# Order of the value-page loads, the first gate-weight blocks and the paged-softmax exponentials between the mixer loop and the output gates

A Trainium2 kernel in raw Bass, reviewed for correctness before it was run.

## The reference

~~~python
import math
import jax, jax.numpy as jnp
from jax import lax
import numpy as np
D_MODEL = 1024
BATCH = 1
SEQ = 512
DEPTH = 2
DEC_BATCH = 8
DEC_SEQ = 1
PAST_LEN = 1024
PAGE_SIZE = 128
DN_HEADS = 4
DN_DK = 128
DN_DV = 128
DN_CONV = 4
DN_CHUNK = 64
DA_HEADS = 4
DA_DH = 64
DA_DV = 2 * DA_DH
FFN_DIM = ((8 * D_MODEL // 3 + 127) // 128) * 128
PLE_DIM = 256
Q_BLOCK = 128
RMS_EPS = 1e-6
DN_QK = DN_HEADS * DN_DK
DN_V = DN_HEADS * DN_DV
DN_CONV_CH = 2 * DN_QK + DN_V
DA_QK = DA_HEADS * 2 * DA_DH
DA_V = DA_HEADS * DA_DV
IN_WIDTHS = (DN_CONV_CH, DN_V, DN_HEADS, DN_HEADS, DA_QK, DA_QK, DA_V, D_MODEL, D_MODEL)
D_IN = DN_CONV_CH + DN_V + 2 * DN_HEADS + 2 * DA_QK + DA_V + 2 * D_MODEL
kernel_name = "hybrid_deltanet_diffattn_macaron_step"
def rmsnorm(x, g):
    xf = x.astype(jnp.float32)
    y = xf * lax.rsqrt(jnp.mean(xf * xf, axis=-1, keepdims=True) + RMS_EPS)
    return (y * g.astype(jnp.float32)).astype(x.dtype)
def l2norm(x):
    xf = x.astype(jnp.float32)
    return xf * lax.rsqrt(jnp.sum(xf * xf, axis=-1, keepdims=True) + 1e-6)
def swiglu(h, w1, w3, w2):
    return (jax.nn.silu(h @ w1) * (h @ w3)) @ w2
def split_in(u):
    idx, acc = [], 0
    for w_ in IN_WIDTHS[:-1]:
        acc += w_
        idx.append(acc)
    return jnp.split(u, idx, axis=-1)
def causal_conv(u, buf, w):
    T = u.shape[1]
    full = jnp.concatenate([buf.astype(u.dtype), u], axis=1)
    out = full[:, 0:T] * w[0]
    for j in range(1, DN_CONV):
        out = out + full[:, j:j + T] * w[j]
    return jax.nn.silu(out), full[:, -(DN_CONV - 1):]
def delta_chunked(q, k, v, g, beta, s0):
    B, T, H, DK = q.shape
    DV = v.shape[-1]
    C = DN_CHUNK
    N = T // C
    def blk(a):
        a = a.reshape((B, N, C, H) + a.shape[3:])
        return a.transpose((1, 0, 3, 2) + tuple(range(4, a.ndim)))
    q, k, v, g, beta = blk(q), blk(k), blk(v), blk(g), blk(beta)
    gc = jnp.cumsum(g, axis=-1)
    idx = jnp.arange(C)
    incl = idx[:, None] >= idx[None, :]
    strict = idx[:, None] > idx[None, :]
    diff = gc[..., :, None] - gc[..., None, :]
    L = jnp.where(incl, jnp.exp(jnp.where(incl, diff, 0.0)), 0.0)
    kb = k * beta[..., None]
    A = jnp.where(strict, jnp.einsum('nbhid,nbhjd->nbhij', kb, k) * L, 0.0)
    M = A + jnp.eye(C, dtype=A.dtype)
    rhs = jnp.concatenate([v * beta[..., None], kb * jnp.exp(gc)[..., None]], axis=-1)
    X = lax.linalg.triangular_solve(M, rhs, left_side=True, lower=True, unit_diagonal=True)
    val, kcd = X[..., :DV], X[..., DV:]
    attn = jnp.einsum('nbhid,nbhjd->nbhij', q, k) * L
    qd = q * jnp.exp(gc)[..., None]
    kd = k * jnp.exp(gc[..., -1:] - gc)[..., None]
    dl = jnp.exp(gc[..., -1])
    def step(S, xs):
        qd_c, kd_c, val_c, kcd_c, attn_c, dl_c = xs
        v_new = val_c - jnp.einsum('bhck,bhkv->bhcv', kcd_c, S)
        o = jnp.einsum('bhck,bhkv->bhcv', qd_c, S) + jnp.einsum('bhij,bhjv->bhiv', attn_c, v_new)
        S = S * dl_c[..., None, None] + jnp.einsum('bhck,bhcv->bhkv', kd_c, v_new)
        return S, o
    S, o = lax.scan(step, s0, (qd, kd, val, kcd, attn, dl))
    o = o.transpose(1, 0, 3, 2, 4).reshape(B, T, H, DV)
    return o, S
def delta_recurrent(q, k, v, g, beta, s0):
    def step(S, xs):
        q_t, k_t, v_t, g_t, b_t = xs
        S = S * jnp.exp(g_t)[..., None, None]
        u = v_t - jnp.einsum('bhk,bhkv->bhv', k_t, S)
        S = S + jnp.einsum('bhk,bhv->bhkv', k_t * b_t[..., None], u)
        o = jnp.einsum('bhk,bhkv->bhv', q_t, S)
        return S, o
    xs = tuple(jnp.moveaxis(a, 1, 0) for a in (q, k, v, g, beta))
    S, o = lax.scan(step, s0, xs)
    return jnp.moveaxis(o, 0, 1), S
def gated_delta_branch(qkv_raw, z, b_raw, a_raw, conv_buf, s0, w_conv, a_log, dt_bias, g_norm, chunked):
    B, T, _ = qkv_raw.shape
    qkv, new_buf = causal_conv(qkv_raw, conv_buf, w_conv)
    q, k, v = jnp.split(qkv, [DN_QK, 2 * DN_QK], axis=-1)
    q = l2norm(q.reshape(B, T, DN_HEADS, DN_DK)) * (DN_DK ** -0.5)
    k = l2norm(k.reshape(B, T, DN_HEADS, DN_DK))
    v = v.reshape(B, T, DN_HEADS, DN_DV).astype(jnp.float32)
    beta = jax.nn.sigmoid(b_raw.astype(jnp.float32))
    g = -jnp.exp(a_log.astype(jnp.float32)) * jax.nn.softplus(a_raw.astype(jnp.float32) + dt_bias.astype(jnp.float32))
    s0 = s0.astype(jnp.float32)
    if chunked:
        o, S = delta_chunked(q, k, v, g, beta, s0)
    else:
        o, S = delta_recurrent(q, k, v, g, beta, s0)
    o = rmsnorm(o, g_norm) * jax.nn.silu(z.reshape(B, T, DN_HEADS, DN_DV).astype(jnp.float32))
    return o.reshape(B, T, DN_V).astype(qkv_raw.dtype), S, new_buf
def alibi_slopes(n):
    return 2.0 ** (-8.0 * jnp.arange(1, n + 1, dtype=jnp.float32) / n)
def diff_attend(q, k, v, q_pos, k_pos, lam):
    scale = DA_DH ** -0.5
    q1, q2 = q[..., :DA_DH], q[..., DA_DH:]
    k1, k2 = k[..., :DA_DH], k[..., DA_DH:]
    dist = (q_pos[:, None] - k_pos[None, :]).astype(jnp.float32)
    slopes = alibi_slopes(DA_HEADS)
    bias = jnp.where(dist >= 0, -slopes[:, None, None] * dist, -jnp.inf)
    s1 = jnp.einsum('bqhd,bkhd->bhqk', q1, k1).astype(jnp.float32) * scale + bias
    s2 = jnp.einsum('bqhd,bkhd->bhqk', q2, k2).astype(jnp.float32) * scale + bias
    attn = jax.nn.softmax(s1, axis=-1) - lam * jax.nn.softmax(s2, axis=-1)
    return jnp.einsum('bhqk,bkhv->bqhv', attn, v.astype(jnp.float32))
def diff_attn_prompt(q, k, v, lam):
    B, T = q.shape[:2]
    nb = T // Q_BLOCK
    qb = q.reshape(B, nb, Q_BLOCK, DA_HEADS, 2 * DA_DH).transpose(1, 0, 2, 3, 4)
    k_pos = jnp.arange(T)
    def one(args):
        q_i, i = args
        q_pos = i * Q_BLOCK + jnp.arange(Q_BLOCK)
        return diff_attend(q_i, k, v, q_pos, k_pos, lam)
    o = lax.map(one, (qb, jnp.arange(nb)))
    return o.transpose(1, 0, 2, 3, 4).reshape(B, T, DA_HEADS, DA_DV)
def diff_attn_sample(q, k_new, v_new, cache_k_l, cache_v_l, page_table, lam):
    DB, T = q.shape[:2]
    past_k = cache_k_l[page_table].reshape(DB, -1, DA_HEADS, 2 * DA_DH)
    past_v = cache_v_l[page_table].reshape(DB, -1, DA_HEADS, DA_DV)
    past_len = past_k.shape[1]
    k_all = jnp.concatenate([past_k, k_new.astype(past_k.dtype)], axis=1)
    v_all = jnp.concatenate([past_v, v_new.astype(past_v.dtype)], axis=1)
    q_pos = past_len + jnp.arange(T)
    k_pos = jnp.arange(past_len + T)
    return diff_attend(q, k_all, v_all, q_pos, k_pos, lam)
def decoder_layer(x, ple, w, layer_idx, conv_buf, s0, cache_k_l, cache_v_l, page_table, is_prompt):
    B, T, _ = x.shape
    h = rmsnorm(x, w['norm_ffn1'])
    x = x + 0.5 * swiglu(h, w['ffn1_w1'], w['ffn1_w3'], w['ffn1_w2'])
    h = rmsnorm(x, w['norm_mix'])
    u = h @ w['w_in']
    dn_qkv, dn_z, dn_b, dn_a, da_q, da_k, da_v, gate_a, gate_b = split_in(u)
    ya, s_new, buf_new = gated_delta_branch(dn_qkv, dn_z, dn_b, dn_a, conv_buf, s0, w['dn_conv_w'],
                                            w['dn_a_log'], w['dn_dt_bias'], w['dn_norm'], is_prompt)
    da_q = da_q.reshape(B, T, DA_HEADS, 2 * DA_DH)
    da_k = da_k.reshape(B, T, DA_HEADS, 2 * DA_DH)
    da_v = da_v.reshape(B, T, DA_HEADS, DA_DV)
    lam_init = 0.8 - 0.6 * math.exp(-0.3 * layer_idx)
    lam = (jnp.exp(jnp.sum(w['lq1'].astype(jnp.float32) * w['lk1'].astype(jnp.float32)))
           - jnp.exp(jnp.sum(w['lq2'].astype(jnp.float32) * w['lk2'].astype(jnp.float32))) + lam_init)
    if is_prompt:
        o = diff_attn_prompt(da_q, da_k, da_v, lam)
    else:
        o = diff_attn_sample(da_q, da_k, da_v, cache_k_l, cache_v_l, page_table, lam)
    yb = (rmsnorm(o, w['da_norm']) * (1.0 - lam_init)).reshape(B, T, DA_V).astype(x.dtype)
    m = jax.nn.sigmoid(gate_a) * (ya @ w['w_a']) + jax.nn.sigmoid(gate_b) * (yb @ w['w_b'])
    x = x + m @ w['w_o']
    h = rmsnorm(x, w['norm_ffn2'])
    x = x + 0.5 * swiglu(h, w['ffn2_w1'], w['ffn2_w3'], w['ffn2_w2'])
    gate = jax.nn.sigmoid(rmsnorm(x, w['norm_ple']) @ w['w_ple_gate'])
    x = x + gate * (ple.astype(x.dtype) @ w['w_ple'])
    return x, da_k, da_v, s_new, buf_new
def setup_inputs(seed: int = 0) -> dict:
    key = jax.random.key(seed)
    ks = iter(jax.random.split(key, 48))
    def nrm(shape, s):
        return jax.random.normal(next(ks), shape, jnp.float32) * s
    def gain(shape):
        return 1.0 + nrm(shape, 0.02)
    n_pages = PAST_LEN // PAGE_SIZE
    used = DEC_BATCH * n_pages
    n_pool = used + (used + 3) // 4
    page_table = jax.random.permutation(next(ks), n_pool)[:used].reshape(DEC_BATCH, n_pages).astype(jnp.int32)
    dt = jnp.exp(jax.random.uniform(next(ks), (DEPTH, DN_HEADS), jnp.float32, math.log(1e-3), math.log(1e-1)))
    dt_bias = dt + jnp.log(-jnp.expm1(-dt))
    a_log = jnp.log(jax.random.uniform(next(ks), (DEPTH, DN_HEADS), jnp.float32, 1.0, 16.0))
    return {
        "x_prompt": nrm((BATCH, SEQ, D_MODEL), 1.0),
        "x_sample": nrm((DEC_BATCH, DEC_SEQ, D_MODEL), 1.0),
        "cache_k": nrm((DEPTH, n_pool, PAGE_SIZE, DA_HEADS, 2 * DA_DH), 1.0),
        "cache_v": nrm((DEPTH, n_pool, PAGE_SIZE, DA_HEADS, DA_DV), 1.0),
        "state_delta": nrm((DEPTH, DEC_BATCH, DN_HEADS, DN_DK, DN_DV), 0.5),
        "state_conv": nrm((DEPTH, DEC_BATCH, DN_CONV - 1, DN_CONV_CH), 1.0),
        "page_table": page_table,
        "p_prompt": nrm((DEPTH, BATCH, SEQ, PLE_DIM), 1.0),
        "p_sample": nrm((DEPTH, DEC_BATCH, DEC_SEQ, PLE_DIM), 1.0),
        "norm_ffn1": gain((DEPTH, D_MODEL)),
        "ffn1_w1": nrm((DEPTH, D_MODEL, FFN_DIM), D_MODEL ** -0.5),
        "ffn1_w3": nrm((DEPTH, D_MODEL, FFN_DIM), D_MODEL ** -0.5),
        "ffn1_w2": nrm((DEPTH, FFN_DIM, D_MODEL), FFN_DIM ** -0.5),
        "norm_mix": gain((DEPTH, D_MODEL)),
        "w_in": nrm((DEPTH, D_MODEL, D_IN), D_MODEL ** -0.5),
        "dn_conv_w": nrm((DEPTH, DN_CONV, DN_CONV_CH), 0.5),
        "dn_a_log": a_log,
        "dn_dt_bias": dt_bias,
        "dn_norm": gain((DEPTH, DN_DV)),
        "da_lambda_q1": nrm((DEPTH, DA_DH), 0.1),
        "da_lambda_k1": nrm((DEPTH, DA_DH), 0.1),
        "da_lambda_q2": nrm((DEPTH, DA_DH), 0.1),
        "da_lambda_k2": nrm((DEPTH, DA_DH), 0.1),
        "da_norm": gain((DEPTH, DA_DV)),
        "w_a": nrm((DEPTH, DN_V, D_MODEL), DN_V ** -0.5),
        "w_b": nrm((DEPTH, DA_V, D_MODEL), DA_V ** -0.5),
        "w_o": nrm((DEPTH, D_MODEL, D_MODEL), D_MODEL ** -0.5),
        "norm_ffn2": gain((DEPTH, D_MODEL)),
        "ffn2_w1": nrm((DEPTH, D_MODEL, FFN_DIM), D_MODEL ** -0.5),
        "ffn2_w3": nrm((DEPTH, D_MODEL, FFN_DIM), D_MODEL ** -0.5),
        "ffn2_w2": nrm((DEPTH, FFN_DIM, D_MODEL), FFN_DIM ** -0.5),
        "norm_ple": gain((DEPTH, D_MODEL)),
        "w_ple_gate": nrm((DEPTH, D_MODEL, D_MODEL), D_MODEL ** -0.5),
        "w_ple": nrm((DEPTH, PLE_DIM, D_MODEL), PLE_DIM ** -0.5),
        "norm_final": gain((D_MODEL,)),
    }
def reference(x_prompt, x_sample, cache_k, cache_v, state_delta, state_conv, page_table, p_prompt, p_sample,
              norm_ffn1, ffn1_w1, ffn1_w3, ffn1_w2, norm_mix, w_in, dn_conv_w, dn_a_log, dn_dt_bias, dn_norm,
              da_lambda_q1, da_lambda_k1, da_lambda_q2, da_lambda_k2, da_norm, w_a, w_b, w_o,
              norm_ffn2, ffn2_w1, ffn2_w3, ffn2_w2, norm_ple, w_ple_gate, w_ple, norm_final):
    xp, xs = x_prompt, x_sample
    kp, vp, sp, cp = [], [], [], []
    ksm, vsm, ssm, csm = [], [], [], []
    for i in range(DEPTH):
        w = dict(norm_ffn1=norm_ffn1[i], ffn1_w1=ffn1_w1[i], ffn1_w3=ffn1_w3[i], ffn1_w2=ffn1_w2[i],
                 norm_mix=norm_mix[i], w_in=w_in[i], dn_conv_w=dn_conv_w[i], dn_a_log=dn_a_log[i],
                 dn_dt_bias=dn_dt_bias[i], dn_norm=dn_norm[i], lq1=da_lambda_q1[i], lk1=da_lambda_k1[i],
                 lq2=da_lambda_q2[i], lk2=da_lambda_k2[i], da_norm=da_norm[i], w_a=w_a[i], w_b=w_b[i],
                 w_o=w_o[i], norm_ffn2=norm_ffn2[i], ffn2_w1=ffn2_w1[i], ffn2_w3=ffn2_w3[i],
                 ffn2_w2=ffn2_w2[i], norm_ple=norm_ple[i], w_ple_gate=w_ple_gate[i], w_ple=w_ple[i])
        B = xp.shape[0]
        zero_buf = jnp.zeros((B, DN_CONV - 1, DN_CONV_CH), xp.dtype)
        zero_s = jnp.zeros((B, DN_HEADS, DN_DK, DN_DV), jnp.float32)
        xp, k_i, v_i, s_i, c_i = decoder_layer(xp, p_prompt[i], w, i, zero_buf, zero_s,
                                               None, None, None, True)
        kp.append(k_i); vp.append(v_i); sp.append(s_i); cp.append(c_i)
        xs, k_i, v_i, s_i, c_i = decoder_layer(xs, p_sample[i], w, i, state_conv[i], state_delta[i],
                                               cache_k[i], cache_v[i], page_table, False)
        ksm.append(k_i); vsm.append(v_i); ssm.append(s_i); csm.append(c_i)
    y_prompt = rmsnorm(xp, norm_final)
    y_sample = rmsnorm(xs, norm_final)
    return (y_prompt, y_sample,
            jnp.stack(kp), jnp.stack(vp), jnp.stack(sp), jnp.stack(cp),
            jnp.stack(ksm), jnp.stack(vsm), jnp.stack(ssm), jnp.stack(csm))
_drawn_inputs = setup_inputs
def setup_inputs(seed=0):
    import zlib
    import numpy as np
    out = dict(_drawn_inputs(seed))
    spreads = {}
    factors = {'norm_ffn1': 3.883,
     'dn_norm': 30.659,
     'da_lambda_k1': 3.523,
     'da_norm': 23.132,
     'norm_ffn2': 6.247,
     'norm_ple': 64.0,
     'norm_final': 8.032}
    for name, (base, spread) in spreads.items():
        noise = np.random.default_rng([zlib.crc32(name.encode()), seed]).standard_normal(out[name].shape)
        drawn = base * np.exp(spread * noise) if base else spread * noise
        out[name] = __import__('jax').numpy.asarray(drawn.astype(out[name].dtype))
    for name, factor in factors.items():
        out[name] = (out[name] * factor).astype(out[name].dtype)
    return out
~~~

## The kernel before

This version deadlocked:

~~~text
DeadlockException: Deadlock detected!
simulate(): machine quiescent with 12 timeline(s) still parked — deadlock:
  core 0 I-3386: parked on DeviceAcquire { device: Engine { engine: PE, component: WAIT_STAGE }, role: OTHER, parts: DeviceParts { mask: 65535, mode: 0 } }
  core 0 I-3386: parked on SemWait { wait: SyncWait { sync_type: semaphore, id: 160, ant_name: Some("q_act"), wait_mode: sem_ge_reg, wait_value: None, wait_reg: Some("PE_tmp_2870") }, receive_overhead_ns: 29 }
  core 0 I-3388: parked on DeviceAcquire { device: Engine { engine: PE, component: WAIT_STAGE }, role: OTHER, parts: DeviceParts { mask: 65535, mode: 0 } }
  core 0 I-5507: parked on SemWait { wait: SyncWait { sync_type: semaphore, id: 100, ant_name: Some("raw_ready0"), wait_mode: sem_ge_reg, wait_value: None, wait_reg: Some("Activation_tmp_5504") }, receive_overhead_ns: 8 }
  core 0 I-5509: parked on DeviceAcquire { device: Engine { engine: Activation, component: WAIT_STAGE }, role: OTHER, parts: DeviceParts { mask: 65535, mode: 0 } }
  core 0 I-6342: parked on SemWait { wait: SyncWait { sync_type: semaphore, id: 102, ant_name: Some("hi_done"), wait_mode: sem_ge_reg, wait_value: None, wait_reg: Some("Pool_tmp_6339") }, receive_overhead_ns: 35 }
  core 0 I-6344: parked on DeviceAcquire { device: Engine { engine: Pool, component: WAIT_STAGE }, role: OTHER, parts: DeviceParts { mask: 65535, mode: 0 } }
[cut]
~~~

Parts that the change does not touch are left out, as marked.

~~~python
import math
from contextlib import ExitStack
import numpy as np
import concourse.bass as bass
from concourse import mybir
ALU = mybir.AluOpType
ACT = mybir.ActivationFunctionType
AXX = mybir.AxisListType.X
F32 = mybir.dt.float32
R32 = mybir.dt.float32r
I32 = mybir.dt.int32
P = 128
D = 1024
KD = D // P
SEQ = 512
NSEQ = 8
T = SEQ + NSEQ
HT = T // 2
DEPTH = 2
H = 4
FF = 2816
KF = FF // P
PLE = 256
PAGE = 128
NPAGE = 8
PAST = PAGE * NPAGE
CONV = 4
NCONV = 12
HD = 64
EPS = 1e-6
IN_Z = 1536
IN_BA = 2048
IN_Q = 2056
IN_GA = 3592
IN_GB = 4616
U_CONV, U_Z, U_Q, U_K, U_V, NU = 0, 12, 16, 20, 24, 28
SCALE = HD ** -0.5
NEG = -1.0e30
C_ID, C_ONE, C_SLOPE, C_LI, C_OML, C_EPS, NCC = 0, 128, 256, 260, 262, 264, 266
LV = 7
M_INCL, M_STRICT, M_UP, M_LOW0, M_LVT, M_HALF, M_DIST = 0, 128, 256, 384, 512, 512 + 128 * LV, 768 + 128 * LV
M_PAST = M_DIST + 512
NCM = M_PAST + NPAGE * H
# ... lines 44 to 55 left out
def mixer_constants():
# ... lines 57 to 69 left out
    c[:, M_DIST:M_DIST + SEQ] = np.where(x <= i, x - i, NEG)
    for g in range(NPAGE):
        for h in range(H):
            slope = 2.0 ** (-8.0 * (h + 1) / H) / SCALE
            c[:, M_PAST + g * H + h] = -slope * (PAST - g * PAGE - np.arange(P))
    return c
class Track:
    def __init__(self, sem, steps, iters, bias):
        self.sem, self.steps, self.iters, self.bias = sem, steps, iters, bias
    def at(self, step, layer, i=0):
        n = len(self.steps)
        return layer * (self.iters * n) + i * n + (self.bias + self.steps.index(step) + 1)
    def begin(self, layer, i=0):
        n = len(self.steps)
        return layer * (self.iters * n) + i * n + self.bias
def hybrid_trunk(nc, A, O):
    ctx = ExitStack()
    with ctx:
        base = [(nc.sbuf_base + 31) // 32 * 32]
        def at(name, shape, dt, offset):
            return nc.alloc_sbuf_tensor_at(name, shape, dt, offset=offset)
        def size(shape):
            return (int(np.prod(shape[1:])) * 4 + 31) // 32 * 32
        class Region:
            def __init__(self, start):
                self.at = start
            def sb(self, name, shape, dt=F32):
                t = at(name, shape, dt, self.at)
                self.at += size(shape)
                return t
        top = Region(base[0])
        sb = top.sb
        X = sb("X", [P, KD, T])
# ... lines 103 to 109 left out
        CC = sb("CC", [P, NCC])
        R = sb("R", [P, T])
# ... lines 112 to 116 left out
        nlam = sb("nlam", [P, 1])
        pages = sb("pages", [1, NSEQ * NPAGE], I32)
        PT = sb("PT", [P, 2, T])
        PTl = at("PTl", [P, 2, T], R32, top.at - size([P, 2, T]))
# ... lines 121 to 130 left out
        U = mix.sb("U", [P, NU, T])
        cm_at = mix.at
        CM = mix.sb("CM", [P, NCM])
# ... lines 134 to 145 left out
        BA = s0.sb("BA", [2 * H, T])
# ... lines 147 to 186 left out
        aq = f.sb("aq", [P, H, NSEQ])
        Sall = f.sb("Sall", [P, NSEQ, NPAGE, 2 * H])
        own = f.sb("own", [P, 2, H, NSEQ])
        ms, eo, ls = (f.sb(n, [P, NSEQ, 2 * H]) for n in ("ms", "eo", "ls"))
        po = f.sb("po", [P, NSEQ, H])
        Pc = f.sb("Pc", [P, NSEQ, NPAGE, H])
        cm64 = f.sb("cm64", [64, 1])
        dg64 = f.sb("dg64", [64, 64])
        ucol, ocol = f.sb("ucol", [P, H]), f.sb("ocol", [P, H])
        assert f.at <= end, (f.at, end)
        vr = Region(scr_at)
        vp = [vr.sb(f"vp{n}", [P, 4, SEQ]) for n in range(2)]
        assert vr.at <= d.at
        Yh = at("Yh", [P, KD, T], R32, g_at)
# ... lines 201 to 219 left out
        ps = ctx.enter_context(nc.psum_tensor("ps", [P, 8, 512], F32))
# ... lines 221 to 223 left out
        def sem(name):
            return ctx.enter_context(nc.semaphore(name))
        NB = 118
        NE = 102
        NH = 32
        FREE = 2
# ... lines 230 to 244 left out
        NORMS = 4
        def stand(eng, name):
            eng.sem_inc(passed[name], 1)
        def pair(b):
# ... lines 249 to 261 left out
        k_load = [sem(f"k_load{n}") for n in range(2)]
        v_load = [sem(f"v_load{n}") for n in range(2)]
        kfree = sem("kfree")
        fin, fin_pe, fin_dve = sem("fin"), sem("fin_pe"), sem("fin_dve")
        t_pe = track("t_pe", "ba tok gcum sab tails states")
# ... lines 267 to 285 left out
        v_pool = track("v_pool", "half0", NSEQ)
        v_dve = track("v_dve", "half1 sum", NSEQ, bias=1)
        v_pe = track("v_pe", "o", NSEQ, bias=1)
        n_act = track("n_act", "z sq0 sq1 rt0 rt1 h0 h1", 4)
        n_pe = track("n_pe", "sum0 sum1", 4)
# ... lines 291 to 293 left out
        p_pe = track("p_pe", "t")
        p_act = track("p_act", "hi")
        p_dve = track("p_dve", "t lo")
        e_act = track("e_act", "s", 4)
# ... lines 298 to 300 left out
        def _(sp_):
# ... lines 302 to 316 left out
            sp_.dma_start(row[0:1, 10:18], A["dn_dt_bias"].rearrange("(o l) h -> o (l h)", o=1)).then_inc(loads, 16)
            sp_.dma_start(pages[:, :], A["page_table"].rearrange("(o s) g -> o (s g)", o=1)).then_inc(loads, 16)
            def slot(L, n, p):
                sp_.wait_ge(split_done, L * NB + (n + 1))
# ... lines 321 to 340 left out
                        src = w2[L, hf * 11 * P:(hf + 1) * 11 * P, :].rearrange("(k p) c -> p k c", p=P)
                        for a0, a1 in ((0, 6), (6, 11)):
                            load(j % 2, (a0, a1), P, src[:, a0:a1, bass.ds(i * 256 + m * P, P)])
            def proj(L, nb, n, c0):
                with sp_.Fori(0, n) as i:
                    for p in range(2):
                        block8(L, nb + 2 * i + p, p, A["w_in"], i * 512 + (c0 + 256 * p))
            with sp_.Fori(0, DEPTH) as L:
                ffn(L, 0, A["ffn1_w1"], A["ffn1_w3"], A["ffn1_w2"])
                sp_.wait_ge(evac, L * NE + (FREE + 30))
                sp_.dma_start(CM[:, :], A["const_mix"]).then_inc(cm_load, 16)
                sp_.dma_start(wba[:, :, :], A["w_in"][L].rearrange("(k p) c -> p k c", p=P)[:, :, IN_BA:IN_BA + P]
                              ).then_inc(ba_load, 16)
                proj(L, 38, 3, 0)
                proj(L, 44, 1, IN_Z)
                proj(L, 46, 3, IN_Q)
                sp_.wait_ge(t_dve.sem, t_dve.at("bt", L))
                sp_.dma_start(scin[:, :], A["state_conv"][L].rearrange("s j c -> (s j) c")).then_inc(sc_load, 16)
                sp_.wait_ge(t_act.sem, t_act.at("tailtok", L))
                sp_.dma_start(O["conv_prompt"][L, 0], tailtok[0:3, :]).then_inc(tail_out, 16)
                sp_.dma_start(O["conv_sample"][L, :, 2, :], tailtok[3:11, :]).then_inc(tail_out, 16)
                sp_.dma_start(O["conv_sample"][L, :, 0:2, :], A["state_conv"][L, :, 1:3, :]).then_inc(tail_out, 16)
                sp_.wait_ge(q_dve.sem, q_dve.at("cols", L))
                stand(sp_, "sp")
                with sp_.Fori(0, H) as c:
                    for j in range(2):
                        s = 2 * c + j
                        sp_.wait_ge(k_dve.sem, k_dve.begin(L, s))
                        sp_.dma_start(st[:, :, :], A["state_delta"][L, bass.ds(s, 1)].rearrange("o h k v -> k (o h) v")
                                      ).then_inc(st_load, 16)
                        for half in range(2):
                            sp_.wait_ge(kfree, L * 16 + s * 2 + (half + 1))
                            for g in range(4):
                                pg = sp_.value_load(pages[0:1, bass.ds(s * NPAGE + (half * 4 + g), 1)],
                                                    min_val=0, max_val=A["cache_k"].shape[1] - 1)
                                sp_.dma_start(kp[half][:, g, :],
                                              A["cache_k"][L, bass.ds(pg, 1)].rearrange("o k h c -> k (o h c)")
                                              ).then_inc(k_load[half], 16)
                        if j == 0:
                            sp_.wait_ge(a_act.sem, a_act.at("tok", L, c))
                            for n, (o, t) in enumerate((("k", ktok), ("v", vtok))):
                                sp_.dma_start(O[o + "_prompt"][L, 0, :, bass.ds(c, 1), :].rearrange("(t p) o c -> p t (o c)", p=P),
                                              t[:, :, :]).then_inc(tok_out, 16)
                                sp_.dma_start(O[o + "_sample"][L, :, 0, bass.ds(c, 1), :].rearrange("s o c -> s (o c)"),
                                              stok[:, n, :]).then_inc(tok_out, 16)
                        sp_.wait_ge(k_dve.sem, k_dve.at("st", L, s))
                        sp_.dma_start(O["delta_sample"][L, bass.ds(s, 1)].rearrange("o h k v -> k (o h) v"), stn[:, :, :]
                                      ).then_inc(st_out, 16)
                sp_.wait_ge(d_dve.sem, d_dve.at("state", L, 3))
                sp_.dma_start(O["delta_prompt"][L, 0].rearrange("h k v -> k h v"), S[:, :, :]).then_inc(s_out, 16)
                with sp_.Fori(0, NSEQ) as s:
                    for half in range(2):
                        if half:
                            sp_.wait_ge(v_dve.sem, v_dve.begin(L, s))
                        else:
                            sp_.wait_ge(v_pe.sem, v_pe.begin(L, s))
                        for g in range(4):
                            pg = sp_.value_load(pages[0:1, bass.ds(s * NPAGE + (half * 4 + g), 1)],
                                                min_val=0, max_val=A["cache_v"].shape[1] - 1)
                            sp_.dma_start(vp[half][:, g, :],
                                          A["cache_v"][L, bass.ds(pg, 1)].rearrange("o k h c -> k (o h c)")
                                          ).then_inc(v_load[half], 16)
                sp_.wait_ge(kfree, L * 16 + (16 + 2))
                sp_.wait_ge(a_dve.sem, a_dve.at("out", L, 3))
                sp_.wait_ge(st_out, L * (NSEQ * 16) + (NSEQ * 16 + 16))
                sp_.wait_ge(tok_out, L * (H * 64) + (H * 64 + 64))
                block8(L, 52, 0, A["w_in"], IN_GA)
                block8(L, 53, 1, A["w_in"], IN_GB)
                sp_.wait_ge(n_dve.sem, n_dve.at("l1", L, 3))
                sp_.dma_start(ptok[:, 0:4, :], A["p_prompt"][L, 0].rearrange("(t p) f -> p t f", p=P)).then_inc(p_load, 16)
                sp_.dma_start(ptok[0:NSEQ, 4, :], A["p_sample"][L, :, 0, :]).then_inc(p_load, 16)
                def pair2(i, n, first=False):
                    if not first:
                        block8(L, n, 0, A["w_in"], i * 256 + IN_GA)
                        block8(L, n + 1, 1, A["w_in"], i * 256 + IN_GB)
                    block8(L, n + 2, 0, A["w_a"], i * 256, k=4)
                    block8(L, n + 3, 1, A["w_b"], i * 256, k=4)
                pair2(0, 52, first=True)
                with sp_.Fori(1, 4) as i:
                    pair2(i, 4 * i + 52)
                with sp_.Fori(0, 2) as i:
                    for p in range(2):
                        block8(L, 68 + 2 * i + p, p, A["w_o"], i * 512 + 256 * p)
                ffn(L, 72, A["ffn2_w1"], A["ffn2_w3"], A["ffn2_w2"])
                with sp_.Fori(0, 4) as i:
                    block8(L, 110 + 2 * i, 0, A["w_ple_gate"], i * 256)
                    block8(L, 111 + 2 * i, 1, A["w_ple"], i * 256, k=2)
            sp_.wait_ge(fin, 1)
            sp_.dma_start(O["y_prompt"][0].rearrange("(t p) f -> p t f", p=P), ytok[:, 0:4, :]).then_inc(outs, 16)
            sp_.dma_start(O["y_sample"][:, 0, :], ytok[0:NSEQ, 4, :]).then_inc(outs, 16)
            sp_.wait_ge(outs, 32)
            sp_.wait_ge(tail_out, DEPTH * 48)
            sp_.wait_ge(s_out, DEPTH * 16)
            sp_.wait_ge(tok_out, (DEPTH * H + 1) * 64)
            sp_.wait_ge(st_out, (DEPTH * NSEQ + 1) * 16)
        def eq(x):
            return x.unsqueeze(2).broadcast_to([x.shape[0], x.shape[1], P])
        def heads(x):
            return x.unsqueeze(1).broadcast_to([P, H, P])
        def bank4(b):
            return ps[:, b, :].rearrange("p (h c) -> p h c", h=H)
        @block.tensor
        def _(pe):
            def product(slot, cols, ks, ms, rh, rl, bank, starts=True, stops=True, before=None, after=None, k0=0):
                for k in range(ks):
                    if before:
                        before(k)
                    for m in range(ms):
                        o = k * cols + m * P
                        h, l = whi[:, slot, o:o + P], wlo[:, slot, o:o + P]
                        for n, (w, x) in enumerate(((h, rh), (h, rl), (l, rh))):
                            for c in range(2):
                                last = nc.tensor.matmul(ps[:, bank + 2 * m + c, 0:HT], w,
                                                        x[:, k0 + k, c * HT:(c + 1) * HT],
                                                        start=starts and k == 0 and n == 0,
                                                        stop=stops and k == ks - 1 and n == 2)
                last.then_inc(block_done, 1)
            def split_ready(L, n):
                pe.wait_ge(split_done, L * NB + n + (FREE + 1))
# ... lines 460 to 463 left out
            def block8(L, n, u, p, nj, k=KD, rh=Hh, rl=Hl, first=False, k0=0):
                split_ready(L, n)
                banks_ready(L, u)
                if p == 1 and nj is not None:
                    pe.wait_ge(rt_ready, L * NORMS + (nj + 1))
                product(p, 256, k, 2, rh, rl, 4 * p, before=h_wait(L, nj) if first else None, k0=k0)
            def norm_sum(L, nj):
                pe.wait_ge(acc_ready, L * NH + KD * (nj + 1))
# ... lines 472 to 502 left out
            with pe.Fori(0, DEPTH) as L:
# ... lines 504 to 521 left out
                pe.wait_ge(t_dve.sem, t_dve.at("ba", L))
                stand(pe, "pe")
                for t in range(4):
                    tr(ps[:, 2, t * 8:t * 8 + 8], BA[:, t * P:(t + 1) * P], 8)
# ... lines 526 to 537 left out
                pe.wait_ge(sc_load, L * 16 + 16)
                stand(pe, "pe")
                for c in range(NCONV):
                    last = tr(ps[:, 0, c * 24:(c + 1) * 24], scin[:, c * P:(c + 1) * P], 24)
# ... lines 542 to 556 left out
                with pe.Fori(0, 4) as c:
# ... lines 558 to 598 left out
                    def state_cols(s):
                        pe.wait_ge(st_load, L * (NSEQ * 16) + s * 16 + 16)
                        pe.wait_ge(k_act.sem, k_act.begin(L, s))
                        for h in range(H):
                            last = nc.tensor.matmul(ps[:, 7, 2 * h:2 * h + 2], st[:, h, :],
# ... lines 604 to 614 left out
                    def invert_low(l):
                        dve(f"u{l - 1}" if l > 1 else "at")
                        each(3, ATl, Ti).then_inc(d_pe.sem, 1)
                    dve("diag")
# ... lines 619 to 667 left out
                pe.wait_ge(q_dve.sem, q_dve.at("max", L))
                stand(pe, "pe")
                tr(ps[0:64, 4, 0:P], ms[:, :, :].rearrange("p s m -> p (s m)")).then_inc(q_pe.sem, 1)
                pe.wait_ge(q_dve.sem, q_dve.at("col", L))
# ... lines 672 to 675 left out
                with pe.Fori(0, NSEQ) as s:
                    pe.wait_ge(v_dve.sem, v_dve.at("sum", L, s))
                    for h in range(H):
                        for g in range(2):
                            last = nc.tensor.matmul(ps[:, 7, bass.ds(s + h * NSEQ, 1)], vp[0][:, g, h * P:(h + 1) * P],
                                                    CC[:, C_ONE:C_ONE + 1], start=g == 0, stop=g == 1)
                    last.then_inc(v_pe.sem, 1)
                with pe.Fori(0, H) as i:
                    for p in range(2):
# ... lines 685 to 689 left out
                pe.wait_ge(n_dve.sem, n_dve.at("l1", L, 3))
                stand(pe, "pe")
                with pe.Fori(0, 4) as i:
                    for j in range(4):
                        y = j >= 2
                        block8(L, 52 + 4 * i + j, 44 + 4 * i + j, j % 2, None if y else 1, k=4 if y else KD,
                               rh=Yh if y else Hh, rl=Yl if y else Hl, k0=4 * (j == 3))
                pe.wait_ge(p_load, L * 32 + 32)
                pe.wait_ge(evac, L * NE + (60 + FREE))
# ... lines 699 to 701 left out
                pe.wait_ge(g_dve.sem, g_dve.at("l", L, 3))
                stand(pe, "pe")
                with pe.Fori(0, 2) as i:
                    for p in range(2):
# ... lines 706 to 709 left out
                pe.wait_ge(p_dve.sem, p_dve.at("lo", L))
                stand(pe, "pe")
                with pe.Fori(0, 4) as i:
                    block8(L, 110 + 2 * i, 94 + 2 * i, 0, 3, first=True)
# ... lines 714 to 745 left out
        def _(act):
            def A_(out, in_, func, **kw):
                return nc.scalar.activation(out, in_, func, **kw)
            def hi(L, n, p, i_half):
                act.wait_ge(block_done, L * NB + n + 1)
                act.wait_ge(raw_ready[p], L * (NB // 2 * 32) + i_half * 32 + 32)
# ... lines 752 to 757 left out
            def ffn(L, nb, ub, nj, hid):
                with act.Fori(0, KF // 2) as i:
                    for p in range(2):
                        m = 2 * i + p
                        hi(L, nb + m + 2, p, i + (nb // 2 + 1))
                        act.wait_ge(ta_ready, L * 2 * KF + m + (hid * KF + 1))
                        A_(ta[:, p, :], ta[:, p, :], ACT.Silu).then_inc(silu_done, 1)
                        act.wait_ge(g_ready, L * 2 * KF + m + (hid * KF + 1))
                        A_(col(Gh, m), tb[:, p, :], ACT.Copy).then_inc(gh_done, 1)
                with act.Fori(0, KD // 2) as i:
                    for j in range(4):
                        hi(L, nb + KF + 4 * i + j + 2, j % 2, 2 * i + (nb // 2 + 11 + j // 2 + 1))
                        if j % 2:
                            m = 2 * i + j // 2
# ... lines 772 to 780 left out
            with act.Fori(0, DEPTH) as L:
                hi(L, 0, 0, 0)
                hi(L, 1, 1, 0)
                ffn(L, 0, 0, 0, 0)
                with act.Fori(0, 3) as i:
                    for p in range(2):
                        hi(L, 40 + 2 * i + p, p, i + 20)
                        for q in range(2):
                            act.wait_ge(cv_ready, L * NCONV + (4 * i + 2 * p + q) + 1)
                            A_(U[:, bass.ds(4 * i + 2 * p + q, 1), 0:SEQ].rearrange("p o t -> p (o t)"), ta[:, q, 0:SEQ],
                               ACT.Silu).then_inc(cv_done, 1)
                for p in range(2):
                    hi(L, 46 + p, p, 23)
                act.wait_ge(ba_load, L * 16 + 16)
                A_(wbah[:, :, :], wba[:, :, :], ACT.Copy).then_inc(t_act.sem, 1)
                with act.Fori(0, 2) as i:
                    for p in range(2):
                        hi(L, 48 + 2 * i + p, p, i + 24)
                act.wait_ge(t_dve.sem, t_dve.at("bt", L))
                A_(beta[:, :, :], bt[:, :, 0:H], ACT.Sigmoid).then_inc(t_act.sem, 1)
# ... lines 801 to 813 left out
                act.wait_ge(t_dve.sem, t_dve.at("csam", L))
                A_(U[:, 0:NCONV, SEQ:T], csam[:, :, :], ACT.Silu).then_inc(t_act.sem, 1)
                act.drain()
                with act.Fori(0, H) as i:
                    for p in range(2):
                        A_(tb[:, p, :], col(U, i + 4 * p), ACT.Square).then_inc(l_act.sem, 1)
                    for p in range(2):
                        act.wait_ge(l_pe.sem, l_pe.at(f"sum{p}", L, i))
                        act.wait_ge(l_dve.sem, l_dve.begin(L, i))
                        A_(halves(ta[:, p, :]), pair(2 * p), ACT.Sqrt, bias=eps).then_inc(l_act.sem, 1)
                with act.Fori(0, 4) as c:
                    def att_tok():
                        act.wait_ge(tok_out, L * (H * 64) + c * 64 + 64)
                        act.wait_ge(a_pe.sem, a_pe.at("tok", L, c))
                        A_(ktok[:, :, :], bank4(4), ACT.Copy)
                        A_(vtok[:, :, :], bank4(5), ACT.Copy)
                        A_(stok[:, :, :], ps[0:NSEQ, 6, 0:2 * P].rearrange("p (a c) -> p a c", a=2), ACT.Copy
                           ).then_inc(a_act.sem, 1)
                    def att_exp(q):
                        n = (q + 1) * P
                        act.wait_ge(a_dve.sem, a_dve.at(f"max{q}", L, c))
                        for m in range(2):
                            last = A_(sc[:, m, 0:n], sc[:, m, 0:n], ACT.Exp, scale=SCALE, bias=nm[:, m:m + 1],
                                      accum_out=sm[:, m:m + 1])
                        last.then_inc(a_act.sem, 1)
                    def att_tr(q):
                        act.wait_ge(a_pe.sem, a_pe.at(f"at{q}", L, c))
                        A_(aT[:, 0:q + 1, q * P:(q + 1) * P], ps[:, 6, 0:(q + 1) * P].rearrange("p (t c) -> p t c", c=P), ACT.Copy
                           ).then_inc(a_act.sem, 1)
                    def query(s):
                        act.wait_ge(k_pool.sem, k_pool.begin(L, s))
                        act.wait_ge(k_pe.sem, k_pe.at("q", L, s))
                        A_(qb[:, :], ps[:, 7, :], ACT.Copy).then_inc(k_act.sem, 1)
                    att_tok()
                    act.wait_ge(d_dve.sem, d_dve.at("dm", L, c))
                    A_(Ds[:, :, :], W1[:, :, :], ACT.Exp, scale=-1.0).then_inc(d_act.sem, 1)
                    A_(ATs[:, :, :], bank4(0), ACT.Exp).then_inc(d_act.sem, 1)
                    A_(Kt[:, :, :], bank4(3), ACT.Copy).then_inc(d_act.sem, 1)
                    att_exp(0)
                    act.wait_ge(d_pe.sem, d_pe.at("vt", L, c))
                    A_(Vt[:, :, :], bank4(0), ACT.Copy).then_inc(d_act.sem, 1)
                    att_tr(0)
                    att_exp(1)
                    query(2 * c)
                    att_tr(1)
                    att_exp(2)
                    att_tr(2)
                    att_exp(3)
                    att_tr(3)
                    query(2 * c + 1)
                act.wait_ge(kfree, L * 16 + (16 + 2))
                stand(act, "act")
                hi(L, 52, 0, 26)
                hi(L, 53, 1, 26)
                act.wait_ge(q_dve.sem, q_dve.at("sub", L))
                A_(Sall[:, :, :, :], Sall[:, :, :, :], ACT.Exp, scale=SCALE)
                A_(eo[:, :, :], eo[:, :, :], ACT.Exp, scale=SCALE).then_inc(q_act.sem, 1)
                act.wait_ge(q_dve.sem, q_dve.at("o", L))
                with act.Fori(0, H) as i:
                    A_(col(U, i + U_Z), col(U, i + U_Z), ACT.Silu).then_inc(n_act.sem, 1)
                    for p, c in enumerate((8, U_Q)):
                        A_(tb[:, p, :], col(U, i + c), ACT.Square).then_inc(n_act.sem, 1)
                    for p in range(2):
                        act.wait_ge(n_pe.sem, n_pe.at(f"sum{p}", L, i))
                        A_(halves(ta[:, p, :]), pair(2 * p), ACT.Sqrt, scale=1.0 / P, bias=eps).then_inc(n_act.sem, 1)
                    for p, c in enumerate((8, U_Q)):
                        act.wait_ge(n_dve.sem, n_dve.at(f"y{p}", L, i))
                        A_(col(Yh, i + 4 * p), col(U, i + c), ACT.Copy).then_inc(n_act.sem, 1)
                with act.Fori(0, 4) as i:
                    for j in range(4):
                        hi(L, 54 + 4 * i + j, j % 2, 2 * i + (27 + j // 2))
                        if j < 2:
                            act.wait_ge(evac, L * NE + (44 + 4 * i + j) + (FREE + 1))
                            A_(sg[:, j, :, :], sg[:, j, :, :], ACT.Sigmoid).then_inc(g_act.sem, 1)
                    act.wait_ge(g_dve.sem, g_dve.at("m", L, i))
                    A_(Mh[:, bass.ds(2 * i, 2), :], mt[:, :, :], ACT.Copy).then_inc(g_act.sem, 1)
                with act.Fori(0, 2) as i:
                    for p in range(2):
                        hi(L, 70 + 2 * i + p, p, i + 35)
                        for q in range(2):
                            split_chunk_act(act, L, 2, 4 * i + 2 * p + q, q, x_ready(L, 60 + 2 * i + p))
                norm_root(L, 2)
                ffn(L, 72, 64, 2, 1)
                A_(PTh[:, :, :], PT[:, :, :], ACT.Copy).then_inc(p_act.sem, 1)
                with act.Fori(0, 3) as i:
                    hi(L, 112 + 2 * i, 0, i + 56)
                    act.wait_ge(evac, L * NE + (94 + 2 * i) + (FREE + 1))
                    A_(ta[:, :, :], ta[:, :, :], ACT.Sigmoid).then_inc(e_act.sem, 1)
                    hi(L, 113 + 2 * i, 1, i + 56)
                act.wait_ge(evac, L * NE + (100 + FREE + 1))
                A_(ta[:, :, :], ta[:, :, :], ACT.Sigmoid).then_inc(e_act.sem, 1)
                act.wait_ge(e_dve.sem, e_dve.at("x", L, 3))
                with act.Fori(0, 4) as i:
                    for p in range(2):
                        split_chunk_act(act, L, 4, 2 * i + p, p, lambda: None)
                norm_root(L, 4)
            act.wait_ge(fin_pe, 1)
            for t in range(4):
                last = A_(ytok[:, t, :].rearrange("p (b c) -> p b c", b=2), ps[:, 2 * t:2 * t + 2, :], ACT.Copy)
            last.then_inc(start_act, 1)
        @block.gpsimd
        def _(pool):
            for s_, v in ((split_done, FREE), (block_done, FREE), (evac, FREE), (h_ready, FREE), (gl_done, FREE),
                          (l_dve.sem, 1), (v_pe.sem, 1), (kfree, 2), (v_dve.sem, 1), (tok_out, 64), (st_out, 16), (cv_done, 2),
                          (k_dve.sem, 1), (k_act.sem, 1), (k_pool.sem, 1)):
                pool.sem_inc(s_, v)
            def lo(L, n, p):
                pool.wait_ge(hi_done, L * NB + n + 1)
# ... lines 922 to 934 left out
            with pool.Fori(0, DEPTH) as L:
# ... lines 936 to 943 left out
                with pool.Fori(0, NSEQ) as s:
                    for half in range(2):
                        pool.wait_ge(k_load[half], L * (NSEQ * 64) + s * 64 + 64)
                        if half == 0:
                            pool.wait_ge(k_act.sem, k_act.at("qb", L, s))
                        nc.gpsimd.tensor_tensor(kp[half][:, :, :], kp[half][:, :, :],
                                                qb[:, :].unsqueeze(1).broadcast_to([P, 4, SEQ]), ALU.mult).then_inc(k_pool.sem, 1)
                lo(L, 52, 0)
                lo(L, 53, 1)
                with pool.Fori(0, NSEQ) as s:
                    pool.wait_ge(q_dve.sem, q_dve.at("done", L))
                    pool.wait_ge(v_load[0], L * (NSEQ * 64) + s * 64 + 64)
                    kh = vp[0][:, :, :].rearrange("p g (h d) -> p (g h) d", d=P)
                    w = Pc[:, bass.ds(s, 1), 0:4, :].rearrange("p o g h -> p (o g h)")
                    nc.gpsimd.tensor_tensor(kh, kh, w.unsqueeze(2).broadcast_to([P, 4 * H, P]), ALU.mult).then_inc(v_pool.sem, 1)
# ... lines 959 to 962 left out
        def _(dve):
            V = nc.vector
# ... lines 965 to 1018 left out
            with dve.Fori(0, DEPTH) as L:
                ffn(L, 0, 0, 0, 0)
                with dve.Fori(0, 3) as i:
                    for p in range(2):
# ... lines 1023 to 1027 left out
                        for j in (3, 2, 1, 0):
                            o = 3 - j
                            for q in range(2):
                                u = col(U, c0 + q)
                                if j == 3:
                                    V.tensor_copy(rawtail[:, bass.ds(c0 + q, 1), :].rearrange("p o t -> p (o t)"), u[:, SEQ - 3:T])
                                    dve.wait_ge(cv_done, L * NCONV + c0 + (q + 1))
                                    V.tensor_scalar(ta[:, q, 0:SEQ], u[:, 0:SEQ], tap(j, c0 + q), None, ALU.mult)
                                else:
                                    last = V.scalar_tensor_tensor(out=ta[:, q, o:SEQ], in0=u[:, 0:SEQ - o], scalar=tap(j, c0 + q),
                                                                  in1=ta[:, q, o:SEQ], op0=ALU.mult, op1=ALU.add)
# ... lines 1039 to 1094 left out
                with dve.Fori(0, H) as i:
                    for p in range(2):
                        dve.wait_ge(l_act.sem, l_act.at(f"rt{p}", L, i))
                        V.reciprocal(ta[:, p, :], ta[:, p, :])
                        dve.drain()
                        V.scalar_tensor_tensor(out=col(U, i + 4 * p), in0=col(U, i + 4 * p), scalar=1.0 if p else P ** -0.5,
                                               in1=ta[:, p, :], op0=ALU.mult, op1=ALU.mult).then_inc(l_dve.sem, 1)
                dve.drain()
# ... lines 1103 to 1116 left out
                with dve.Fori(0, 4) as c:
# ... lines 1118 to 1148 left out
                    def att_out():
                        dve.wait_ge(a_pe.sem, a_pe.at("out", L, c))
                        stand(dve, "dve")
                        V.tensor_copy(U[:, bass.ds(c + U_Q, 1), 0:SEQ].rearrange("p o t -> p (o t)"), ps[:, 4, :]
                                      ).then_inc(a_dve.sem, 1)
# ... lines 1154 to 1167 left out
                    def delta_state(s):
# ... lines 1169 to 1174 left out
                        TT(diag[:, :, :], heads(ident), eq(U[:, U_Q:U_Q + 4, bass.ds(s + SEQ, 1)].rearrange("p h o -> p (h o)")),
                           ALU.mult).then_inc(k_dve.sem, 1)
                    def key_sum(s, half):
                        dve.wait_ge(k_pool.sem, k_pool.at(f"half{half}", L, s))
                        V.reduce_sum(Sall[:, bass.ds(s, 1), 4 * half:4 * half + 4, :].rearrange("p o g m -> p (o g m)"),
                                     kp[half][:, :, :].rearrange("p g (m d) -> p (g m) d", d=HD), AXX).then_inc(kfree, 1)
                    def invert_low(l):
                        pe_(f"w{l}")
# ... lines 1183 to 1257 left out
                    pe_("out")
                    stand(dve, "dve")
                    V.tensor_copy(U[:, 8:12, bass.ds(c * P, P)], bank4(3)).then_inc(d_dve.sem, 1)
                    TT(S[:, :, :], S[:, :, :], cc(dl), ALU.mult)
# ... lines 1262 to 1266 left out
                for s in range(NSEQ):
                    TT(Sall[:, s, :, :].rearrange("p g (h m) -> p (g h) m", m=2),
                       Sall[:, s, :, :].rearrange("p g (h m) -> p (g h) m", m=2),
                       CM[:, M_PAST:M_PAST + NPAGE * H].unsqueeze(2).broadcast_to([P, NPAGE * H, 2]), ALU.add)
                dve.drain()
                V.reduce_max(ms[:, :, :], Sall[:, :, :, :].rearrange("p s g m -> p s m g"), AXX).then_inc(q_dve.sem, 1)
# ... lines 1273 to 1282 left out
                def pages_(x):
                    return x[:, :, :].unsqueeze(2).broadcast_to([P, NSEQ, NPAGE, 2 * H])
                TT(Sall[:, :, :, :], Sall[:, :, :, :], pages_(ms), ALU.subtract)
                TT(hm(eo), ow, hm(ms), ALU.subtract).then_inc(q_dve.sem, 1)
                dve.wait_ge(q_pe.sem, q_pe.at("sum", L))
                V.reduce_sum(ls[:, :, :], ps[:, 6, :].rearrange("p (s g m) -> p s m g", s=NSEQ, g=NPAGE), AXX)
                dve.drain()
                TT(ls[:, :, :], ls[:, :, :], eo[:, :, :], ALU.add)
# ... lines 1291 to 1302 left out
                with dve.Fori(0, NSEQ) as s:
                    dve.wait_ge(v_load[1], L * (NSEQ * 64) + s * 64 + 64)
                    w = Pc[:, bass.ds(s, 1), 4:8, :].rearrange("p o g h -> p (o g h)")
                    kh = vp[1][:, :, :].rearrange("p g (h d) -> p (g h) d", d=P)
                    TT(kh, kh, w.unsqueeze(2).broadcast_to([P, 4 * H, P]), ALU.mult)
                    dve.drain()
                    TT(vp[1][:, 0:2, :], vp[1][:, 0:2, :], vp[1][:, 2:4, :], ALU.add).then_inc(v_dve.sem, 1)
                    dve.wait_ge(v_pool.sem, v_pool.at("half0", L, s))
                    TT(vp[0][:, 0:2, :], vp[0][:, 0:2, :], vp[0][:, 2:4, :], ALU.add)
                    dve.drain()
                    TT(vp[0][:, 0:2, :], vp[0][:, 0:2, :], vp[1][:, 0:2, :], ALU.add).then_inc(v_dve.sem, 1)
                dve.drain()
                dve.wait_ge(v_pe.sem, v_pe.at("o", L, NSEQ - 1))
                TT(aq[:, :, :], U[:, U_V:U_V + 4, SEQ:T], po[:, :, :].rearrange("p s h -> p h s"), ALU.mult)
                dve.drain()
# ... lines 1318 to 1333 left out
                with dve.Fori(0, 4) as i:
                    for j in range(4):
                        done(L, 52 + 4 * i + j)
                        if j >= 2:
                            dve.wait_ge(g_act.sem, g_act.at("sa" if j == 2 else "sb", L, i))
                        for q in range(2):
                            b = halves(R[:, :]) if j < 2 else halves(sg[:, j - 2, q, :])
                            o = (sg[:, j % 2, q, :], sg[:, j % 2, q, :], mt[:, q, :], gt2[:, q, :])[j]
                            last = TT(halves(o), pair(4 * (j % 2) + 2 * q), b, ALU.mult)
# ... lines 1343 to 1363 left out
                ffn(L, 72, 64, 2, 1)
                dve.wait_ge(p_act.sem, p_act.at("hi", L))
                TT(PTl[:, :, :], PT[:, :, :], PTh[:, :, :].bitcast(F32), ALU.subtract).then_inc(p_dve.sem, 1)
                with dve.Fori(0, 4) as i:
# ... lines 1368 to 1392 left out
_CONST = dict(const_core=core_constants, const_mix=mixer_constants)
_OUTS = [
# ... lines 1395 to 1400 left out
def kernel(**inputs):
# ... lines 1402 to 1405 left out
    for name, a in [*inputs.items(), *((n, f()) for n, f in _CONST.items())]:
        a = np.ascontiguousarray(a)
        arrays[f"in_{name}"] = a
        ins[name] = nc.dram_tensor(f"in_{name}", a.shape, mybir.dt.from_np(a.dtype), kind="ExternalInput").ap()
    for name, shape in _OUTS:
        outs[name] = nc.dram_tensor(f"out_{name}", shape, F32, kind="ExternalOutput").ap()
# ... lines 1412 to 1415 left out
~~~

## The change

The version before stopped because the sync queue issued all eight value-page trips before weight blocks 52 and 53, while the scalar and Pool engines needed those blocks before they could help finish a value trip. The new order loads the value pages of sequence 0 early, then issues blocks 52 and 53, then streams sequences 1 to 7. The scalar engine runs the paged-softmax exponentials first and splits the two weight blocks afterwards. Its own wait on `kfree` is dropped, since the waits on `q_dve` and `raw_ready` already come after it.

~~~diff
--- before.py
+++ after.py
@@ -387,26 +387,31 @@
                         sp_.dma_start(O["delta_sample"][L, bass.ds(s, 1)].rearrange("o h k v -> k (o h) v"), stn[:, :, :]
                                       ).then_inc(st_out, 16)
                 sp_.wait_ge(d_dve.sem, d_dve.at("state", L, 3))
                 sp_.dma_start(O["delta_prompt"][L, 0].rearrange("h k v -> k h v"), S[:, :, :]).then_inc(s_out, 16)
-                with sp_.Fori(0, NSEQ) as s:
+                def values(s, half):
+                    if half:
+                        sp_.wait_ge(v_dve.sem, v_dve.begin(L, s))
+                    else:
+                        sp_.wait_ge(v_pe.sem, v_pe.begin(L, s))
+                    for g in range(4):
+                        pg = sp_.value_load(pages[0:1, bass.ds(s * NPAGE + (half * 4 + g), 1)],
+                                            min_val=0, max_val=A["cache_v"].shape[1] - 1)
+                        sp_.dma_start(vp[half][:, g, :],
+                                      A["cache_v"][L, bass.ds(pg, 1)].rearrange("o k h c -> k (o h c)")
+                                      ).then_inc(v_load[half], 16)
+                with sp_.Fori(0, 1) as s:
                     for half in range(2):
-                        if half:
-                            sp_.wait_ge(v_dve.sem, v_dve.begin(L, s))
-                        else:
-                            sp_.wait_ge(v_pe.sem, v_pe.begin(L, s))
-                        for g in range(4):
-                            pg = sp_.value_load(pages[0:1, bass.ds(s * NPAGE + (half * 4 + g), 1)],
-                                                min_val=0, max_val=A["cache_v"].shape[1] - 1)
-                            sp_.dma_start(vp[half][:, g, :],
-                                          A["cache_v"][L, bass.ds(pg, 1)].rearrange("o k h c -> k (o h c)")
-                                          ).then_inc(v_load[half], 16)
+                        values(s, half)
                 sp_.wait_ge(kfree, L * 16 + (16 + 2))
                 sp_.wait_ge(a_dve.sem, a_dve.at("out", L, 3))
                 sp_.wait_ge(st_out, L * (NSEQ * 16) + (NSEQ * 16 + 16))
                 sp_.wait_ge(tok_out, L * (H * 64) + (H * 64 + 64))
                 block8(L, 52, 0, A["w_in"], IN_GA)
                 block8(L, 53, 1, A["w_in"], IN_GB)
+                with sp_.Fori(1, NSEQ) as s:
+                    for half in range(2):
+                        values(s, half)
                 sp_.wait_ge(n_dve.sem, n_dve.at("l1", L, 3))
                 sp_.dma_start(ptok[:, 0:4, :], A["p_prompt"][L, 0].rearrange("(t p) f -> p t f", p=P)).then_inc(p_load, 16)
                 sp_.dma_start(ptok[0:NSEQ, 4, :], A["p_sample"][L, :, 0, :]).then_inc(p_load, 16)
                 def pair2(i, n, first=False):
@@ -860,15 +865,13 @@
                     att_tr(2)
                     att_exp(3)
                     att_tr(3)
                     query(2 * c + 1)
-                act.wait_ge(kfree, L * 16 + (16 + 2))
-                stand(act, "act")
-                hi(L, 52, 0, 26)
-                hi(L, 53, 1, 26)
                 act.wait_ge(q_dve.sem, q_dve.at("sub", L))
                 A_(Sall[:, :, :, :], Sall[:, :, :, :], ACT.Exp, scale=SCALE)
                 A_(eo[:, :, :], eo[:, :, :], ACT.Exp, scale=SCALE).then_inc(q_act.sem, 1)
+                hi(L, 52, 0, 26)
+                hi(L, 53, 1, 26)
                 act.wait_ge(q_dve.sem, q_dve.at("o", L))
                 with act.Fori(0, H) as i:
                     A_(col(U, i + U_Z), col(U, i + U_Z), ACT.Silu).then_inc(n_act.sem, 1)
                     for p, c in enumerate((8, U_Q)):
~~~

## The check

The check is the build for the chip, then a run in the instruction-level simulator with its race detector on. The run must end, and the outputs must be finite and agree with the reference within bounds. The ways it can end:

A. it passes
B. a data race: two accesses to the same memory (SBUF, PSUM or DRAM) that nothing orders, a PSUM bank conflict among them
C. a semaphore race: a wait that different increments can meet, or an increment or clear that is not ordered with a wait and can change what the wait sees
D. deadlock or hang: instructions wait on each other for ever, whether the build finds the cycle, the simulator stops, or the run times out
E. NaN or inf turns up in an output or on the way
F. wrong values: finite, but they differ from the reference by more than the check allows
G. a read of memory that was never written or still holds another tile's data, or an access out of bounds
H. the build refuses the kernel: no space, an operand or instruction that the hardware rules do not allow, or a check of the builder such as low-precision accumulation
I. the chip stops the program with an error

## The review, before the run

**The old cycle.** SP at s=1 waited for `v_pe.begin(L, 1)`. That needed PE, then DVE `sum`, then Pool `half0`. Pool sat in `lo(L, 52, 0)` on `hi_done`. ACT sat in `hi(L, 52, 0, 26)` on `raw_ready0`, a load that SP issued only after the value loop. ACT also held back `q_act`, which parked PE.

**New order on SP.**
- `values(0, 0)` waits for `v_pe.begin(L,0)` = 8L+1. `values(0, 1)` waits for `v_dve.begin(L,0)` = 16L+1. Both are met by Pool's initial increment or by the previous layer.
- `kfree` reaches 2+16 per layer, against `L * 16 + (16 + 2)`. `st_out` reaches 16+128 and `tok_out` 64+256. All three match.
- Block 52 needs `split_done` >= 53, which is blocks 0..50 with the bias of 2. Block 53 needs 0..51. Neither depends on 52, and 51 is the last projection block.

**ACT and Pool.**
- The exponentials wait only for `q_dve.at("sub", L)`, so PE gets `q_act` without any weight load.
- `hi(53)` needs `block_done` 54, which is 52 blocks plus 2, all finished before attention.
- `raw_ready[0]` must reach 27*32. Even blocks 0..52 are 27 loads of 32.
- Pool's `lo(52)` and `lo(53)` then complete, and Pool enters its value loop.

**Value loop, trip by trip.**
- Pool waits for `v_load[0]` at 64(s+1), from four DMAs of 16.
- DVE waits for `v_load[1]`, adds `half1`, waits for `v_pool` and adds `sum` = 16L+2s+3. PE waits for exactly that and increments `v_pe`.
- `values(s+1, 0)` follows PE's read of `vp[0]`. `values(s+1, 1)` follows DVE's last read of `vp[1]`.
- A load semaphore never has two trips in flight. This meets the Trainium skill's DMA page, which warns that a later transfer's partial increments can fill an earlier wait.
- The two SP loops cover s=0 and s=1..7 once each. `Fori(0, 1)` already occurs through `proj(L, 44, 1, IN_Z)`, and `Fori(1, 4)` is also in use.

**The dropped `act.wait_ge(kfree, ...)`.** `hi` reads raw data that SP loads only after its own waits on `kfree`, `a_dve`, `st_out` and `tok_out`, so `raw_ready` carries that order to ACT. `q_dve` "sub" also comes after every `key_sum` in DVE program order. The dropped `stand(act, "act")` only incremented `passed["act"]`. No visible line waits on `passed`, but some lines are not shown.

**Buffers.**
- `vp` starts at `scr_at`, over mixer scratch. `values(0)` is issued at the same point as before, after `d_dve` "state" of c=3. The earlier run should have issued those layer-0 DMAs and ended in deadlock with no race reported.
- Trip 0 can overlap `hi` and `lo` of 52/53. Those touch only the raw, `whi` and `wlo` slots, which look separate from `scr_at`; the layout lines are not shown.
- `Sall` and `eo` go from DVE through `q_dve` to ACT, through `q_act` to PE, and through `q_pe` back to DVE.

**PSUM.** Value matmuls write bank 7. ACT's last `query` read of that bank precedes `q_act` in ACT order. DVE's next use follows `v_pe.at("o", L, NSEQ - 1)` = 8L+9, which is 1+8(L+1). Each two-matmul group closes before the next `start`, so the bank-wide clearing of written-bits described on the skill's PSUM page harms no open group.

**Values.** Pages 0..3 and 4..7 take `Pc[:, s, 0:4]` and `4:8` as 16 groups of 128. The adds fold eight pages into two, and PE sums both over partitions. Shapes and weights agree.

**Least trust.** The `values(0)` prefetch into aliased scratch ahead of the `a_dve` "out" wait deserves the least. Next is everything after `q_act`, including layer 1, which the deadlocked run never reached.

A 0.66, B 0.12, C 0.03, D 0.07, E 0.02, F 0.06, G 0.02, H 0.01, I 0.01

Forecast: A.

## The result

The version passed the check.

## Why

The earlier run decides the main point. It parked PE on `q_act`, the scalar engine on `raw_ready0` and Pool on `hi_done`.

In the old code order, SP ran all eight value trips and only then reached `block8(L, 52, 0, A["w_in"], IN_GA)`. The scalar engine had `hi(L, 52, 0, 26)` before the exponentials that increment `q_act`. Pool had `lo(L, 52, 0)` before its value loop.

SP at s=1 therefore waited for `v_pe.begin(L, 1)` = 8L+2, one increment more than 8L+1. PE gives that increment only after `q_act` and after DVE's `sum`, and `sum` needs Pool's `half0`. Pool and the scalar engine both stood behind the load of block 52, which SP held back. The cycle closes in the first layer. SP's own parked line is not in the printed log, so its place is read from the code.

**The SP order breaks the cycle.** Trip 0 needs 8L+1 and 16L+1, which are already there. SP then waits on `kfree`, `a_dve`, `st_out` and `tok_out`. None of these needs a value trip, and blocks 52 and 53 follow. Moving only the scalar engine's code would have left Pool in `lo(L, 52, 0)` and SP at s=1, so by the counts it would still deadlock (not run). Moving only SP's code appears to be enough to break the cycle, with the scalar change letting PE have `q_act` sooner (not run).

**Where the rest of the value loop stands.** `with sp_.Fori(1, NSEQ) as s:` comes before SP's wait on `n_dve.at("l1", L, 3)`. DVE has its value loop and the wait `v_pe.at("o", L, NSEQ - 1)` ahead of what appears to be its normalisation loop, whose lines are left out. Put after the `n_dve` wait, the SP loop would have been late: SP would wait for DVE, and DVE for pages of s=1 that SP had not issued. That would be a deadlock (not run).

**Trip counts.** `Fori(0, 1)` and `Fori(1, NSEQ)` cover s=0 to 7 once. Each half adds 8 × 64 = 512 per layer to its `v_load`, which is what `L * (NSEQ * 64) + s * 64 + 64` expects. Starting the second loop at 0 would have found the waits for s=0 already met, so the pages would be written over while Pool or DVE could still use them (not run).

**Reuse of the page buffers.** `vp[0]` is refilled after PE's `o` of the trip before, and `vp[1]` after DVE's `sum`, its last reader. Both waits keep their values in the new helper.

**The removed `kfree` wait.** `hi` waits on `raw_ready[p]` for 27 × 32 per layer-local count, and that 27th load leaves SP only after `sp_.wait_ge(kfree, L * 16 + (16 + 2))`. The scalar engine is also behind `q_dve` "sub", which DVE reaches after its key sums. The run passed with the race detector on, so no conflict was reported without that wait, and no wait was left unmet for ever without the removed `stand(act, "act")`.

**What is not settled.** The layout lines that would show which buffers share bytes with `vp`, the raw slots and the split weights are left out, as are parts of the bodies of `hi` and `lo`. The pass shows no reported conflict, not which of the two orders above, through SP or through `q_dve`, is the one needed.

## On a chip

Nothing shown ran on a chip, so the time gained by the new order and the real overlap of the value loads with the splits stay open. The moved exponentials would go through the activation tables, for which the Trainium skill's page "ScalarE: Activation LUTs" gives a measured error of up to 165 ULP for `exp` on inputs in [1, 2); whether the simulator models this is not shown.

## The review in hindsight

The review was right, and one step decided it: it rebuilt the old cycle from the three printed waits, then followed the new SP order until Pool could leave `lo(52)` and `lo(53)` and enter the value loop. Counting each trip through `v_load`, `v_pool`, `v_dve` and `v_pe` closed the deadlock question, and tracing `raw_ready` back to SP's own waits closed the removed `kfree` wait.

It named the aliased scratch under `values(0)` as the least trusted place. The layout lines for it are left out, so some doubt was fair, though the issue point had not moved.

One thing it did not separate is which of the two moves is needed. Its account of the old cycle holds the answer: Pool's place before its value loop makes the SP move the necessary one. This did not change the forecast.

## What to carry to other kernels

When a load queue deadlocks, write down for each engine what it must pass before its next step, and move the load that the others are standing behind ahead of the trips that need them, keeping the waits that free its buffer. Then check the other end too: the moved loop must still come before any wait that depends on its last trip. When a direct wait is removed, find the later semaphore that carries the same order, confirm that its producer itself waits for the same event, and check that nothing the removed wait guarded now runs before that semaphore.
